# A change to a kernel

A Trainium2 kernel in raw Bass. Each change is traced through the code before it is run; then its result is given, and at the end why.

## The inputs

From the reference program:

~~~python
D_MODEL = 1024
BATCH = 1
SEQ = 1024
DEPTH = 1
D_MIX = D_MODEL
D_LRU = D_MIX // 2
D_SGU = D_MIX - D_LRU
LRU_HEADS = 8
LRU_HEAD_DIM = D_LRU // LRU_HEADS
CONV_WIDTH = 4
LRU_C = 8.0
SGU_HEADS = 8
SGU_HEAD_DIM = D_SGU // SGU_HEADS
CHUNK = 128
N_EXPERTS = 32
TOP_K = 4
D_EXPERT = D_MODEL
SWIGLU_ALPHA = 1.702
SWIGLU_LIMIT = 7.0
EXPERT_BLOCK = 128
EPS = 1e-6
kernel_name = 'hymba_style_rglru_sgu_moe_adaln_layer'
_drawn_inputs = setup_inputs
def setup_inputs(seed: int = 0) -> dict:
    key = jax.random.key(seed)
    ks = jax.random.split(key, 32)
    f32 = jnp.float32
    L = DEPTH
    def nrm(k, shape, scale):
        return jax.random.normal(k, shape, f32) * scale
    def gain(k, shape):
        return 1.0 + 0.1 * jax.random.normal(k, shape, f32)
    a0 = jax.random.uniform(ks[12], (L, D_LRU), f32, 0.9, 0.999)
    a_base = a0 ** (1.0 / LRU_C)
    lru_lambda = jnp.log(a_base) - jnp.log1p(-a_base)
    return {
        'x': nrm(ks[0], (BATCH, SEQ, D_MODEL), 1.0),
        'c': nrm(ks[1], (BATCH, D_MODEL), 1.0),
        'ada_w': nrm(ks[2], (L, D_MODEL, 6 * D_MODEL), 0.5 * D_MODEL ** -0.5),
        'ada_b': nrm(ks[3], (L, 6 * D_MODEL), 0.02),
        'norm1_g': gain(ks[4], (L, D_MODEL)),
        'w_in': nrm(ks[5], (L, D_MODEL, 2 * D_MIX), D_MODEL ** -0.5),
        'conv_w': nrm(ks[6], (L, CONV_WIDTH, D_LRU), CONV_WIDTH ** -0.5),
        'conv_b': nrm(ks[7], (L, D_LRU), 0.02),
        'lru_wr': nrm(ks[8], (L, LRU_HEADS, LRU_HEAD_DIM, LRU_HEAD_DIM), LRU_HEAD_DIM ** -0.5),
        'lru_br': nrm(ks[9], (L, D_LRU), 0.1),
        'lru_wi': nrm(ks[10], (L, LRU_HEADS, LRU_HEAD_DIM, LRU_HEAD_DIM), LRU_HEAD_DIM ** -0.5),
        'lru_bi': nrm(ks[11], (L, D_LRU), 0.1),
        'lru_lambda': lru_lambda,
        'sgu_ln_g': gain(ks[13], (L, D_SGU)),
        'sgu_ln_b': nrm(ks[14], (L, D_SGU), 0.02),
        'sgu_w': nrm(ks[15], (L, SGU_HEADS, CHUNK, CHUNK), 0.5 * CHUNK ** -0.5),
        'sgu_b': 1.0 + nrm(ks[16], (L, SGU_HEADS, CHUNK), 0.1),
        'gnorm_lru_g': gain(ks[17], (L, D_LRU)),
        'gnorm_sgu_g': gain(ks[18], (L, D_SGU)),
        'w_out': nrm(ks[19], (L, D_MIX, D_MODEL), D_MIX ** -0.5),
        'norm2_g': gain(ks[20], (L, D_MODEL)),
        'router_w': nrm(ks[21], (L, D_MODEL, N_EXPERTS), D_MODEL ** -0.5),
        'router_b': nrm(ks[22], (L, N_EXPERTS), 0.01),
        'exp_w_gu': nrm(ks[23], (L, N_EXPERTS, D_MODEL, 2 * D_EXPERT), D_MODEL ** -0.5),
        'exp_b_gu': nrm(ks[24], (L, N_EXPERTS, 2 * D_EXPERT), 0.02),
        'exp_w_down': nrm(ks[25], (L, N_EXPERTS, D_EXPERT, D_MODEL), D_EXPERT ** -0.5),
        'exp_b_down': nrm(ks[26], (L, N_EXPERTS, D_MODEL), 0.02),
        'final_g': gain(ks[27], (D_MODEL,)),
    }
def setup_inputs(seed=0):
    import zlib
    import numpy as np
    out = dict(_drawn_inputs(seed))
    spreads = {}
    factors = {'conv_b': 2.976,
     'lru_br': 7.272,
     'lru_bi': 4.824,
     'sgu_ln_g': 5.187,
     'sgu_ln_b': 50.203,
     'router_b': 4.954,
     'exp_b_gu': 8.0,
     'exp_b_down': 8.0,
     'sgu_b': 3.448}
    for name, (base, spread) in spreads.items():
        noise = np.random.default_rng([zlib.crc32(name.encode()), seed]).standard_normal(out[name].shape)
        drawn = base * np.exp(spread * noise) if base else spread * noise
        out[name] = __import__('jax').numpy.asarray(drawn.astype(out[name].dtype))
    for name, factor in factors.items():
        out[name] = (out[name] * factor).astype(out[name].dtype)
    return out
~~~

## The kernel

This version passes the check below. Parts that the changes do not touch are left out, as marked.

~~~python
from contextlib import ExitStack
import concourse.bass as bass
from concourse import mybir
F32 = mybir.dt.float32
BF16 = mybir.dt.bfloat16
I32 = mybir.dt.int32
ACT = mybir.ActivationFunctionType
ALU = mybir.AluOpType
AX = mybir.AxisListType
P = 128
D = 1024
S = 1024
KT = D // P
# ... lines 14 to 17 left out
NE = 32
TOPK = 4
SLOTS = 128
NB = S // SLOTS
UNIT = 32
UMAX = SLOTS // UNIT
MAX_ITEMS = NE + S * TOPK // SLOTS
MAX_UNITS = NE + S * TOPK // UNIT
ROUND = float(2 ** 23)
EPS = 1e-6
ALPHA = 1.702
LIMIT = 7.0
NEG = -3.0e38
TRASH = SLOTS
SEMW = 16
PARAM_ROWS = [("c", 8), ("norm1_g", 8), ("norm2_g", 8), ("conv_b", 4), ("lru_br", 4), ("lru_bi", 4),
              ("lru_lambda", 4), ("gnorm_lru_g", 4), ("gnorm_sgu_g", 4), ("conv_w", 16), ("ada_b", 48)]
ROW = {}
_n = 0
for _name, _rows in PARAM_ROWS:
    ROW[_name] = _n
    _n += _rows
NROWS = _n
SH1, SC1, G1, SH2, SC2, G2 = (8 * i for i in range(6))
DENSE = [("ada", 0), ("ada", 1), ("ada", 2), ("ada", 3), ("win", 0), ("ada", 4), ("ada", 5), ("win", 1),
         ("ada", 6), ("ada", 7), ("win", 2), ("ada", 8), ("ada", 9), ("win", 3), ("ada", 10), ("ada", 11),
         ("wout", 0), ("wout", 1)]
# ... lines 45 to 50 stand in the diff
WORD = 96
CUM_ITEMS, CUM_UNITS, EXPERT_AT = WORDS * WORD, WORDS * WORD + NE, WORDS * WORD + 2 * NE
KEY = 64.0
TABLE = MAX_ITEMS + 8
BIAS = 768
LISTS = MAX_ITEMS + 3
TURNED_AFTER = {3: (0, 1, 2), 4: (3,), 5: (4,), 6: (5,), 7: (7,)}
def bank_jobs():
    jobs = [("cols", 0, "dve")]
    jobs += [("mod", j, "dve") for j in range(4)]
    jobs += [("zT", (k, th), "dve" if k % 2 else "act") for th in range(2) for k in range(KT)]
    jobs += [("xa", (m, th), "dve") for m in range(CT) for th in range(2)]
    jobs += [("g1row", q, "dve") for q in range(2)]
    jobs += [("wm", q, "dve") for q in range(2)]
    def gates(ct):
        return [(g, (ct, th), "act") for g in ("rec", "inp") for th in range(2)]
    for ct in range(CT):
        jobs += [("ya", (ct, th), "act") for th in range(2)]
# ... lines 69 to 87 left out
    def turned(*tiles):
        return [("z2T", (t, half), "dve" if half else "act") for t in tiles for half in range(2)]
# ... lines 90 to 108 left out
JOB = {(name, i): n for n, (name, i, _) in enumerate(JOBS)}
# ... lines 110 to 118 left out
def build(nc, ins, out):
# ... lines 120 to 123 left out
    hs_rows = nc.dram_tensor("hs_rows", (S + TRASH, D), F32, kind="Internal").ap()
    shift_rows = nc.dram_tensor("shift_rows", (2, D), F32, kind="Internal").ap()
    acc_rows = nc.dram_tensor("acc_rows", (S + TRASH, D), F32, kind="Internal").ap()
    with ExitStack() as ctx:
        def sb(name, shape, dt=F32):
            return ctx.enter_context(nc.sbuf_tensor(name, shape, dt))
        def sem(name):
            return ctx.enter_context(nc.semaphore(name))
        big = sb("big", [P, 6, 4096])
        r1 = sb("r1", [P, 8192])
        r2 = sb("r2", [P, 16384])
        psum = ctx.enter_context(nc.psum_tensor("psum", [P, BANKS, BANK], F32))
        def ring(key):
            return big[:, DENSE_AT[key] % DENSE_SLOTS, :].rearrange("p (k n) -> p k n", k=8)
        lru_t = big[:, 4, :].rearrange("p (i n) -> p i n", i=4)
        s5 = big[:, 5, :]
# ... lines 140 to 157 left out
        zT = r1[:, :].rearrange("p (k n) -> p k n", k=KT)
        h_rows = r1[:, :].rearrange("p (t n) -> p t n", t=TT)
# ... lines 160 to 170 left out
        actT = r2[:, 3072:4096].rearrange("p (u k n) -> p u k n", u=UMAX, k=KT)
# ... lines 172 to 190 left out
        items_i = rt[0:1, 0:EXPERT_AT + NE].bitcast(I32)
        ident = sb("ident", [P, P])
        ones = sb("ones", [P, P])
        before = lru_t[:, 0, 0:P]
# ... lines 195 to 202 left out
        g1row = sb("g1row", [P, D])
# ... lines 204 to 236 left out
        final_g = big[:, SLOT_OF_PAIR[0], 0:D]
# ... lines 238 to 279 left out
        bias_in = sem("bias_in")
        router_scaled = sem("router_scaled")
        shift_summed = sem("shift_summed")
        h_half = sem("h_half")
        rank_filled = sem("rank_filled")
        slots_made = sem("slots_made")
        tables_made = sem("tables_made")
        items_filled = sem("items_filled")
        first_in = [sem(f"first_in{u}") for u in range(UMAX)]
        first_blocked = sem("first_blocked")
        first_made = [sem(f"first_made{c}") for c in range(2)]
        exp_made = sem("exp_made")
        top_made = sem("top_made")
        sel_made = sem("sel_made")
        rsum_made = sem("rsum_made")
        gates_made = sem("gates_made")
        places_made = sem("places_made")
# ... lines 297 to 303 stand in the diff
        idx_made = sem("idx_made")
        rows_in = sem("rows_in")
        may_start = sem("may_start")
        copy_made = sem("copy_made")
        rows_repeated = sem("rows_repeated")
        rows_taken = sem("rows_taken")
        z_blocked = sem("z_blocked")
        freed = [sem(f"freed{c}") for c in range(3)]
        z_made = [sem(f"z_made{c}") for c in range(2)]
        affine2_made = sem("affine2_made")
        shift_out = sem("shift_out")
        shift2_made = sem("shift2_made")
        gu_made = sem("gu_made")
        gate_biased = sem("gate_biased")
        lin_biased = sem("lin_biased")
        gate_made = sem("gate_made")
        lin_made = sem("lin_made")
# ... lines 321 to 332 left out
        fin_scaled = sem("fin_scaled")
        fin_made = sem("fin_made")
        stored = sem("stored")
        def item_value(eng, what, g, low, high):
            return eng.value_load(items_i[0:1, bass.ds(g + what * WORD, 1)], min_val=low, max_val=high)
        def item_count(eng):
            return eng.value_load(items_i[0:1, CUM_ITEMS + NE - 1:CUM_ITEMS + NE], min_val=NE, max_val=MAX_ITEMS)
        def by_units(eng, units, u, body):
            with eng.If_lt(units, u + 1):
                eng.nop()
            with eng.Else():
                body()
                eng.nop()
        def bank_of(n):
            return psum[:, n % BANKS, :]
        def wait_drained(eng, n):
            who, count = drained_by(n)
# ... lines 350 to 366 stand in the diff
            return w_down[bass.ds(e, 1)].rearrange("o (p k) n -> (o p) k n", k=KT)[:, 2 * (q - 8):2 * (q - 8) + 2, :]
        block = ctx.enter_context(nc.Block())
        @block.sync
        def _(sp_):
            for name, rows in PARAM_ROWS:
                src = ins[name]
                pat = {2: "a (r p) -> (a r) p", 3: "a w (r p) -> (a w r) p"}[len(src.shape)]
                sp_.dma_start(prow[ROW[name]:ROW[name] + rows, :], src.rearrange(pat, p=P)).then_inc(param_in, SEMW)
            for n, (kind, j) in enumerate(DENSE):
                if n == DENSE_SLOTS:
                    for t in range(TT):
                        sp_.dma_start(x_rows[:, t, :], x[t * P:(t + 1) * P, :]).then_inc(x_in[t], SEMW)
                if n >= DENSE_SLOTS:
                    old, i = DENSE[n - DENSE_SLOTS]
                    if old == "ada":
                        sp_.wait_ge(gemv_made, i + 1)
                    else:
                        last = ("v", TT - 1) if i == 3 else (("xa", "ya", "u")[i], (CT - 1, 1))
                        sp_.wait_ge(filled, JOB[last] + 1)
                w = {"ada": ada_w, "win": w_in, "wout": w_out}[kind]
                sp_.dma_start(ring((kind, j)), w[:, j * 512:(j + 1) * 512].rearrange("(k p) n -> p k n", p=P)
                              ).then_inc(dense_in[n % DENSE_SLOTS], SEMW)
# ... lines 389 to 396 stand in the diff
                    rows = bias_rows[32 * j:32 * j + 32, at:at + BIAS]
                    sp_.dma_start(rows[:, 0:512].rearrange("p (a n) -> p a n", a=2),
                                  ins["exp_b_gu"][0, bass.ds(e, 1), :].rearrange("o (a n) -> o a n", a=2)
                                  [:, :, 256 * j:256 * j + 256].broadcast_to([UNIT, 2, 256])).then_inc(bias_in, SEMW)
                    sp_.dma_start(rows[:, 512:768],
                                  ins["exp_b_down"][0, bass.ds(e, 1), 256 * j:256 * j + 256].broadcast_to([UNIT, 256])
                                  ).then_inc(bias_in, SEMW)
            for q in range(CHUNKS):
                if q == 0:
                    sp_.wait_ge(gemv_made, 12)
                if q == 4:
                    sp_.wait_ge(filled, JOB[("ssq", (1, 1))] + 1)
                if q == 6:
                    sp_.wait_ge(filled, JOB[("wo", (TT - 1, 1))] + 1)
                    sp_.wait_ge(hs_out, SEMW * (2 + TT))
                if q == 8:
                    for u in range(UMAX):
                        sp_.wait_ge(first_in[u], SEMW)
                    bias_in_rows(0, 0)
# ... lines 416 to 430 stand in the diff
                            used = sp_.value_load(items_i[0:1, CUM_UNITS + place - 2:CUM_UNITS + place - 1],
                                                  min_val=1, max_val=MAX_UNITS)
                            sp_.wait_ge(dn_drained, used)
                        bias_in_rows(e, place)
            total = item_count(sp_)
            sp_.wait_ge(freed[1], total)
            sp_.dma_start(final_g, ins["final_g"].rearrange("(a n) -> a n", a=1).broadcast_to([P, D])
                          ).then_inc(fing_in, SEMW)
            units = sp_.value_load(items_i[0:1, CUM_UNITS + NE - 1:CUM_UNITS + NE], min_val=NE, max_val=MAX_UNITS)
            sp_.wait_ge(acc_out, units * SEMW + SEMW * TT)
            for t in range(TT):
                sp_.dma_start(h_rows[:, t, :], acc_rows[t * P:(t + 1) * P, :]).then_inc(fin_in[t], SEMW)
            for t in range(TT):
                sp_.wait_ge(fin_made, t + 1)
                sp_.dma_start(out_rows[t * P:(t + 1) * P, :], h_rows[:, t, :]).then_inc(stored, SEMW)
            sp_.wait_ge(stored, SEMW * TT)
        @block.gpsimd
        def _(pool):
# ... lines 449 to 501 left out
            pool.dma_start(g1row[:, :], ins["ada_b"][0:1, 2 * D:3 * D].broadcast_to([P, D])).then_inc(rowpar_in, SEMW)
            pool.dma_start(rb_rows[:, :], ins["router_b"].broadcast_to([P, NE])).then_inc(rowpar_in, SEMW)
            for i in range(4):
                pool.dma_start(g2_rows[32 * i:32 * i + 32, :],
                               ins["ada_b"][0:1, 5 * D + 256 * i:5 * D + 256 * i + 256].broadcast_to([UNIT, 256])
# ... lines 507 to 539 left out
            def first_gather():
                pool.wait_ge(idx_made, 1)
                pool.sem_inc(may_start, 1)
                for u in range(UMAX):
                    pool.indirect_dma_start(z_quarters[:, u, :], None, hs_quarters,
                                            bass.IndirectOffsetOnAxis(ap=quarter_of[:, u:u + 1], axis=0)
                                            ).then_inc(first_in[u], SEMW)
            def gather(turn, step):
                pool.wait_ge(idx_made, turn + 1)
                pool.wait_ge(z_blocked, turn)
                pool.sem_inc(may_start, 1)
                step(pool.tensor_copy(gather_idx[:, :], quarter_of[:, bass.ds(turn * UMAX, UMAX)]))
                pool.sem_inc(may_start, 1)
                for u in range(UMAX):
                    pool.indirect_dma_start(z_quarters[:, u, :], None, hs_quarters,
                                            bass.IndirectOffsetOnAxis(ap=gather_idx[:, u:u + 1], axis=0)
                                            ).then_inc(rows_in, SEMW)
            def scatter(prior, u):
                pool.wait_ge(y_made, prior + (u + 1))
                pool.sem_inc(may_start, 1)
                pool.indirect_dma_start(acc_quarters, bass.IndirectOffsetOnAxis(ap=scatter_idx[:, u:u + 1], axis=0),
# ... lines 561 to 573 left out
            total = item_count(pool)
            base = chain[0]
            with pool.Fori(0, total) as g:
                count_ = [0]
                def step(ins_):
# ... lines 579 to 581 left out
                units = pool.to_reg(item_value(pool, IT_UNITS, g, 1, UMAX))
                prior = item_value(pool, IT_BEFORE, g, 0, MAX_UNITS)
                gather(g + 2, step)
                pool.wait_ge(acc_out, prior * SEMW + SEMW * TT)
                pool.sem_inc(may_start, 1)
                step(pool.tensor_copy(scatter_idx[:, :], quarter_of[:, bass.ds(g * UMAX, UMAX)]))
# ... lines 588 to 590 left out
                def scatter_2():
                    scatter(prior, 2)
                    by_units(pool, units, 3, scatter_3)
                def scatter_1():
                    scatter(prior, 1)
                    by_units(pool, units, 2, scatter_2)
                by_units(pool, units, 1, scatter_1)
            pool.wait_ge(rows_in, (total + 1) * (UMAX * SEMW))
        @block.scalar
        def _(act):
# ... lines 601 to 612 left out
            for t in range(TT):
                act.wait_ge(x_in[t], SEMW)
                link(act.activation(r1[:, 0:D], x_rows[:, t, :], ACT.Square, accum_out=ssum[:, t:t + 1]))
                act.activation(srt[:, t:t + 1], ssum[:, t:t + 1], ACT.Sqrt, bias=eps[:, 0:1], scale=1.0 / D
# ... lines 617 to 669 left out
            def variance_root(half):
                act.wait_ge(bn_made, half + 1)
                act.activation(srt[:, 4 * half:4 * half + 4], bn2[:, 4 * half:4 * half + 4, 1], ACT.Sqrt,
# ... lines 673 to 683 left out
            def norm_h(t):
# ... lines 685 to 690 left out
                act.activation(srt[:, t:t + 1], ssum[:, t:t + 1], ACT.Sqrt, bias=eps[:, 0:1], scale=1.0 / D
# ... lines 692 to 695 left out
            def turned(t):
# ... lines 697 to 699 left out
                at = (t % 4) * P
                act.activation(z2T[:, 0:4, at:at + P], b.rearrange("p (k n) -> p k n", k=4), ACT.Copy
# ... lines 702 to 712 left out
            def modulate(turn, half):
                act.wait_ge(z_blocked, turn + 1)
                for k in range(4 * half, 4 * half + 4):
                    ins_ = act.activation(izT[:, k, :].rearrange("p (u n) -> p u n", u=UMAX), z_blocks[:, :, k, :],
                                          ACT.Identity, bias=shift2[:, 1, k:k + 1], scale=shift2[:, 0, k:k + 1])
                ins_.then_inc(z_made[half], 1)
# ... lines 719 to 721 left out
            def modulate_first(half, u0, u1):
                for k in range(4 * half, 4 * half + 4):
# ... lines 724 to 729 left out
            for half in range(2):
                modulate_first(half, 0, 1).then_inc(first_made[half], 1)
            act.activation(srt[:, 0:1], eps[:, 0:1], ACT.Sigmoid)
            act.wait_ge(z_blocked, 1)
            for half in range(2):
                modulate_first(half, 1, UMAX).then_inc(z_made[half], 1)
            act.wait_ge(items_ready, 1)
            total = item_count(act)
            with act.Fori(0, total) as g:
                units = act.to_reg(item_value(act, IT_UNITS, g, 1, UMAX))
                prior = item_value(act, IT_BEFORE, g, 0, MAX_UNITS)
                act.wait_ge(freed[0], g + 1)
# ... lines 742 to 745 left out
                def sigmoid_2():
                    sigmoid(prior, 2)
                    by_units(act, units, 3, sigmoid_3)
                def sigmoid_1():
                    sigmoid(prior, 1)
                    by_units(act, units, 2, sigmoid_2)
                by_units(act, units, 1, sigmoid_1)
                act.wait_ge(freed[1], g + 1)
                modulate(g + 1, 1)
            for t in range(TT):
                act.wait_ge(fin_in[t], SEMW)
                act.activation(r2[:, t * D:(t + 1) * D], h_rows[:, t, :], ACT.Square, accum_out=ssum[:, t:t + 1]
                               ).then_inc(fin_sum, 1)
                act.wait_ge(fin_sum, t + 1)
                act.activation(srt[:, t:t + 1], ssum[:, t:t + 1], ACT.Sqrt, bias=eps[:, 0:1], scale=1.0 / D
                               ).then_inc(fin_root, 1)
        @block.tensor
        def _(pe):
# ... lines 764 to 782 left out
            def gate_2_row(q):
                b = open_bank("g2row", q)
                pe.wait_ge(gemv_made, 10 + q + 1)
                for i in range(2):
                    at = 32 * (2 * q + i)
                    last = pe.matmul(b[at:at + 32, 0:256], ones[:, 0:UNIT], gacc[:, q, 256 * i:256 * i + 256],
# ... lines 789 to 888 left out
            def turn_half(t, half):
                b = open_bank("z2T", (t, half))
                for k in range(4 * half, 4 * half + 4):
                    at = (k % 4) * P
                    last = pe.transpose(b[:, at:at + P], h_rows[:, t, k * P:(k + 1) * P], ident[:, :])
                last.then_inc(filled, 1)
            def turn_tile(t):
                pe.wait_ge(h_made, t + 1)
                for half in range(2):
                    turn_half(t, half)
            def logits(th):
                b = open_bank("lgT", th)
                for half in range(2):
                    wait_drained(pe, JOB[("z2T", (4 * th + 3, half))])
                    for k in range(4 * half, 4 * half + 4):
# ... lines 904 to 962 left out
            def make_list(n, release=None):
# ... lines 964 to 966 left out
                for t in range(TT):
                    values = first6[:, t, :] if isinstance(n, int) and n == 1 else cur6[:, t, :]
                    last = pe.matmul(psum[:, 6, 0:6], onehot[:, t, :], values,
                                     start=(t == 0), stop=(t == TT - 1), skip_group_check=True)
                    if t == 0 and release is not None:
                        last.then_inc(release, 1)
                last.then_inc(list_made, 1)
            def repeat_rows(n, release=None):
                pe.wait_ge(list_read, n)
                if not (isinstance(n, int) and n == 1):
                    pe.wait_ge(rows_taken, n - 1)
                for u in range(UMAX):
                    ins_ = pe.matmul(psum[:, 7, 6 * u:6 * u + 6], repeat[:, u, :, :].rearrange("p i n -> p (i n)"),
                                     lst_b, start=(u == 0), stop=True, skip_group_check=True)
                    if u == 0 and release is not None:
                        ins_.then_inc(release, 1)
                ins_.then_inc(rows_repeated, 1)
# ... lines 984 to 1008 stand in the diff
                                         start=(k == 0), stop=(k == KT - 1), skip_group_check=True)
                        if release is not None and k == 4 * half and j == 0:
                            last.then_inc(release, 1)
                    if between is not None:
# ... lines 1013 to 1029 stand in the diff
            pe.wait_ge(tables_made, 1)
            repeat_rows(1)
            def make_places():
                pe.wait_ge(places_made, 1)
                pe.matmul(psum[:, 5, 0:2 * NE], ones_b[0:NE, :], placed[0:NE, :], start=True, stop=True,
                          skip_group_check=True).then_inc(places_filled, 1)
            def make_items():
                pe.wait_ge(item_f_made, 1)
                for i in range(WORDS):
                    last = pe.matmul(psum[0:1, 5, i * WORD:i * WORD + TABLE], it_b[:, i:i + 1], ident_b[:, 0:TABLE],
# ... lines 1040 to 1068 stand in the diff
            repeat_rows(2)
            make_list(3)
            by_units(pe, units, 3, first_3a)
            repeat_rows(3, release=freed[0])
            by_units(pe, units, 1, first_1b)
            make_list(4)
# ... lines 1075 to 1123 stand in the diff
            def link(ins_):
                chain[0] += 1
                ins_.then_inc(dve_chain, 1)
                dve.wait_ge(dve_chain, chain[0])
            def take(name, i):
                n = JOB[(name, i)]
                dve.wait_ge(filled, n + 1)
                return bank_of(n)
            def col(name, i=0, n=1):
                return cols[:, ROW[name] + i:ROW[name] + i + n]
            b = take("cols", 0)
            dve.tensor_copy(cols[:, :], b[:, 0:NROWS]).then_inc(dve_drained, 1)
            dve.wait_ge(dve_drained, 1)
            link(dve.tensor_scalar(sp[:, 0, :], col("lru_lambda", 0, 4), -1.0, None, ALU.mult))
            dve.tensor_tensor(sp[:, 1, :], col("lru_lambda", 0, 4), sp[:, 0, :], ALU.max).then_inc(sp_exp, 1)
            def mod_products(j):
                n = DENSE_AT[("ada", j)]
                dve.wait_ge(dense_in[n % DENSE_SLOTS], SEMW * (n // DENSE_SLOTS + 1))
# ... lines 1142 to 1145 left out
                for k in range(1, KT):
                    ins_ = dve.scalar_tensor_tensor(out=a, in0=w[:, k, :], scalar=cact[:, k:k + 1], in1=a,
# ... lines 1148 to 1195 left out
            def conv(ct):
                w = [col("conv_w", 4 * j + ct) for j in range(4)]
                link(dve.tensor_scalar(lru_t[:, 0, :], xaT[:, ct, :], w[3], col("conv_b", ct), ALU.mult, ALU.add))
                for j in (1, 2, 3):
                    ins_ = dve.scalar_tensor_tensor(out=lru_t[:, 0, j:S], in0=xaT[:, ct, 0:S - j], scalar=w[3 - j],
# ... lines 1201 to 1234 left out
            def norm_heads(grp, th, src, gain):
                dve.wait_ge(act_drained, drained_by(JOB[("ssq", (grp, th))])[1])
                link(dve.reciprocal(xaT[:, 2 * grp + th, 512:1024], xaT[:, 2 * grp + th, 0:512]))
                for ct in range(CT):
                    ins_ = dve.scalar_tensor_tensor(
# ... lines 1240 to 1268 left out
            def normalise_v(half):
                for t in range(4 * half, 4 * half + 4):
# ... lines 1271 to 1276 left out
                dve.wait_ge(bn_root, half + 1)
                link(dve.reciprocal(rstd[:, 4 * half:4 * half + 4], srt[:, 4 * half:4 * half + 4]))
                for t in range(4 * half, 4 * half + 4):
                    dve.tensor_scalar(v_rows[:, t, :], v_rows[:, t, :], bn2[:, t, 0:1], rstd[:, t:t + 1],
                                      ALU.subtract, ALU.mult).then_inc(v_normed, 1)
            def gate_sgu(half):
                for t in range(4 * half, 4 * half + 4):
# ... lines 1284 to 1319 left out
            def turned(t):
                b = take("z2T", (t, 1))
                at = (t % 4) * P
                dve.tensor_copy(z2T[:, 4:8, at:at + P], b.rearrange("p (k n) -> p k n", k=4)).then_inc(dve_drained, 1)
# ... lines 1324 to 1389 left out
            def rows_here(n, step):
                dve.wait_ge(rows_repeated, n)
                step(dve.tensor_copy(rows6, psum[:, 7, 0:6 * UMAX].rearrange("p (u i) -> p u i", i=6)))
                dve.sem_inc(rows_taken, 1)
            def make_idx(turn, step):
                step(dve.scalar_tensor_tensor(out=row_t[:, 0, :], in0=rows6[:, :, 0], scalar=float(4 * P),
                                              in1=rows6[:, :, 1], op0=ALU.mult, op1=ALU.add))
                step(dve.scalar_tensor_tensor(out=row_t[:, 1, :], in0=rows6[:, :, 2], scalar=-1.0,
                                              in1=slot_quarter[:, 1, :], op0=ALU.add, op1=ALU.mult))
                dve.scalar_tensor_tensor(out=quarter_of[:, bass.ds(turn * UMAX, UMAX)], in0=row_t[:, 0, :],
                                         scalar=quarter[:, 0:1], in1=row_t[:, 1, :], op0=ALU.add, op1=ALU.add
                                         ).then_inc(idx_made, 1)
            def make_gates(turn, step):
                step(dve.tensor_tensor(row_t[:, 2, :], rows6[:, :, 4], rows6[:, :, 5], ALU.add))
                step(dve.tensor_tensor(gate_of[:, bass.ds(turn * UMAX, UMAX)], rows6[:, :, 3], row_t[:, 2, :], ALU.add))
            read_list(1)
            rows_here(1, link)
            make_idx(0, link)
# ... lines 1408 to 1419 left out
            def at_least_one(number, count, size):
                link(dve.tensor_scalar(number, count, 1.0 / size, 0.5 - 0.25 / size, ALU.mult, ALU.add))
# ... lines 1422 to 1484 left out
            link(dve.tensor_copy(items_i[0:1, CUM_ITEMS:CUM_ITEMS + NE], cum[0:1, :]))
            link(dve.tensor_copy(items_i[0:1, CUM_UNITS:CUM_UNITS + NE], cumu[0:1, :]))
            link(dve.tensor_copy(items_i[0:1, EXPERT_AT:EXPERT_AT + NE], at_place[0:1, NE:2 * NE]))
            dve.tensor_copy(items_i[0:1, 0:WORDS * WORD].rearrange("o (i g) -> o i g", i=WORDS)[:, :, 0:TABLE],
                            psum[0:1, 5, 0:WORDS * WORD].rearrange("o (i g) -> o i g", i=WORDS)[:, :, 0:TABLE]
                            ).then_inc(items_ready, 1)
            dve.wait_ge(items_ready, 1)
            def current(e):
                return dve.tensor_copy(cur6[:, :, :], gate_tab.rearrange("p e t i -> p (e t i)")
                                       [:, bass.ds(e * (TT * 6), TT * 6)].rearrange("p (t i) -> p t i", t=TT))
            def make_onehot(turn):
                start = item_value(dve, IT_START, turn, 0, (NB - 1) * UMAX)
                e = item_value(dve, IT_E, turn, 0, NE - 1)
                slots = iota_s[:, bass.ds(start * UNIT, SLOTS)]
                ranks = rank.rearrange("p t e -> p (t e)")[:, bass.DynSlice(e, TT, step=NE)]
# ... lines 1500 to 1502 left out
            def block_rows(turn):
                dve.wait_ge(rows_in, turn * (UMAX * SEMW))
                dve.wait_ge(z_made[0], turn)
                dve.wait_ge(z_made[1], turn)
# ... lines 1507 to 1513 left out
            rows_here(2, link)
            make_idx(1, link)
            make_gates(1, link)
            read_list(3)
            make_onehot(2)
            rows_here(3, link)
            make_gates(0, link)
            read_list(4)
            total = item_count(dve)
            base = chain[0]
            STEPS = 1 + TAKE_STEPS
            with dve.Fori(0, total) as g:
                count_ = [0]
                def step(ins_):
                    count_[0] += 1
                    ins_.then_inc(dve_chain, 1)
                    dve.wait_ge(dve_chain, g * STEPS + (base + count_[0]))
                units = dve.to_reg(item_value(dve, IT_UNITS, g, 1, UMAX))
                prior = item_value(dve, IT_BEFORE, g, 0, MAX_UNITS)
# ... lines 1533 to 1538 stand in the diff
                    dve.wait_ge(gu_made, prior + (u + 1))
                    dve.tensor_tensor(gate_u, psum[:, u, 0:256], bias_rows[:, bass.ds(bias_at, 256)], ALU.add
                                      ).then_inc(gate_biased, 1)
                    dve.scalar_tensor_tensor(out=lin_u, in0=psum[:, u, 256:512], scalar=1.0,
                                             in1=bias_rows[:, bass.ds(bias_at + 256, 256)], op0=ALU.add, op1=ALU.add
                                             ).then_inc(lin_biased, 1)
                    dve.wait_ge(gate_biased, prior + (u + 1))
                    dve.tensor_scalar(gate_u, gate_u, LIMIT, None, ALU.min).then_inc(gate_made, 1)
                    dve.wait_ge(lin_biased, prior + (u + 1))
                    dve.tensor_scalar(lin_u, lin_u, LIMIT + 1.0, 1.0 - LIMIT, ALU.min, ALU.max).then_inc(lin_made, 1)
                    dve.wait_ge(lin_made, prior + (u + 1))
                    dve.wait_ge(sig_made, prior + (u + 1))
                    dve.tensor_tensor(gsig_sb[:, u % 2, :], gate_u, sig_sb[:, u % 2, :], ALU.mult).then_inc(gsig_made, 1)
                    dve.wait_ge(gsig_made, prior + (u + 1))
                    dve.tensor_tensor(act_sb[:, u % 2, :], lin_u, gsig_sb[:, u % 2, :], ALU.mult).then_inc(act_made, 1)
                    dve.wait_ge(act_made, prior + (u + 1))
                    dve.transpose(actT[:, u, :, :], act_sb[:, u % 2, :].rearrange("p (n k) -> p k n", k=KT)).then_inc(at_made, 1)
                def result(u):
                    dve.wait_ge(dn_made, prior + (u + 1))
                    dve.tensor_tensor(y_sb[:, u, :], psum[:, 4 + u % 2, 0:256],
                                      bias_rows[:, bass.ds(bias_at + 512, 256)], ALU.add).then_inc(dn_drained, 1)
                    dve.wait_ge(dn_drained, prior + (u + 1))
                    dve.scalar_tensor_tensor(out=y_sb[:, u, :], in0=y_sb[:, u, :], scalar=gate_cur[:, u:u + 1],
                                             in1=g2_rows[:, :], op0=ALU.mult, op1=ALU.mult).then_inc(y_made, 1)
                dve.wait_ge(bias_in, place * (8 * SEMW) + 8 * SEMW)
                activate(0)
                def activate_3():
                    activate(3)
                def activate_2():
                    activate(2)
                    by_units(dve, units, 3, activate_3)
                def activate_1():
# ... lines 1571 to 1579 stand in the diff
                result(0)
                def result_3():
                    result(3)
                def result_2():
                    result(2)
                    by_units(dve, units, 3, result_3)
                def result_1():
                    result(1)
                    by_units(dve, units, 2, result_2)
                by_units(dve, units, 1, result_1)
                assert count_[0] == STEPS
            dve.wait_ge(fing_in, SEMW)
            for t in range(TT):
                dve.wait_ge(fin_root, t + 1)
                dve.reciprocal(rstd[:, t:t + 1], srt[:, t:t + 1]).then_inc(fin_rstd, 1)
                dve.wait_ge(fin_rstd, t + 1)
                dve.scalar_tensor_tensor(out=h_rows[:, t, :], in0=h_rows[:, t, :], scalar=rstd[:, t:t + 1],
                                         in1=final_g, op0=ALU.mult, op1=ALU.mult).then_inc(fin_made, 1)
# ... lines 1598 to 1600 left out
def kernel(**inputs):
# ... lines 1602 to 1611 left out
    out = nc.dram_tensor("out_dram", (1, S, D), _mybir.dt.float32, kind="ExternalOutput").ap()
# ... lines 1613 to 1615 left out
~~~

## The check

Each version is built for the chip and then run in the instruction-level simulator with its race detector on. The run must end, and the outputs must be finite and agree with the reference within bounds. A version can fail by a data race, a semaphore race, a deadlock, NaN or inf, wrong values, a read of memory that it has not written, or a refusal by the build. The simulator fills memory that was never written with NaN and refuses most reads of bytes that still belong to an earlier tile.

## Change 1, to the kernel above

~~~diff
--- before.py
+++ after.py
@@ -45,6 +45,7 @@
 DENSE_AT = {key: n for n, key in enumerate(DENSE)}
 DENSE_SLOTS = 4
 CHUNKS = 12
+THIRDS = 4
 SLOT_OF_PAIR = (2, 3, 4, 0, 1, 5)
 WORDS = 5
 IT_E, IT_START, IT_UNITS, IT_BEFORE, IT_PLACE = range(WORDS)
@@ -297,7 +298,7 @@
         places_filled = sem("places_filled")
         item_f_made = sem("item_f_made")
         items_ready = sem("items_ready")
-        w_arrived = [sem(f"w_arrived{q}") for q in range(CHUNKS)]
+        w_arrived = [[sem(f"w_arrived{q}_{turn}") for q in range(CHUNKS)] for turn in range(2)]
         hot_made = sem("hot_made")
         list_made = sem("list_made")
         list_read = sem("list_read")
@@ -350,17 +351,19 @@
             eng.wait_ge(act_drained if who == "act" else dve_drained, count)
         LAST_ACT = sum(j[2] == "act" for j in JOBS)
         LAST_DVE = sum(j[2] == "dve" for j in JOBS)
-        def gu_slab(k):
-            at = (k % 2) * 2048
-            return big[:, SLOT_OF_PAIR[k // 2], at:at + 2048]
-        def down_slab(f):
-            at = (f % 4) * D
-            return big[:, SLOT_OF_PAIR[4 + f // 4], at:at + D]
-        def chunk_tile(q):
-            if q < 8:
-                return gu_slab(q)
-            at = (q % 2) * 2048
-            return big[:, SLOT_OF_PAIR[q // 2], at:at + 2048].rearrange("p (k n) -> p k n", k=2)
+        def third_of(place, c):
+            return (3 * place + c) % THIRDS
+        def in_third(third, at, size):
+            if third == THIRDS - 1:
+                return r1[:, at:at + size]
+            return big[:, SLOT_OF_PAIR[2 * third + at // 4096], at % 4096:at % 4096 + size]
+        def gu_slab(place, k):
+            return in_third(third_of(place, k // 4), (k % 4) * 2048, 2048)
+        def down_slab(place, f):
+            return in_third(third_of(place, 2), f * D, D)
+        def chunk_tile(place, q):
+            tile = in_third(third_of(place, q // 4), (q % 4) * 2048, 2048)
+            return tile if q < 8 else tile.rearrange("p (k n) -> p k n", k=2)
         def chunk_source(e, q):
             if q < 8:
                 return w_gu[bass.ds(e, 1)].rearrange("o (p k) n -> k (o p) n", k=KT)[q]
@@ -389,8 +392,8 @@
             sp_.wait_ge(filled, JOB[("v", TT - 1)] + 1)
             for t in range(TT):
                 sp_.dma_start(h_rows[:, t, :], x[t * P:(t + 1) * P, :]).then_inc(xr_in[t], SEMW)
-            def load_chunk(e, q):
-                sp_.dma_start(chunk_tile(q), chunk_source(e, q)).then_inc(w_arrived[q], SEMW)
+            def load_chunk(place, e, q):
+                sp_.dma_start(chunk_tile(place, q), chunk_source(e, q)).then_inc(w_arrived[place % 2][q], SEMW)
             def bias_in_rows(e, place):
                 at = (place % 2) * BIAS
                 for j in range(4):
@@ -416,15 +419,22 @@
                 if q == 10:
                     sp_.wait_ge(gates_made, 1)
                     sp_.wait_ge(places_filled, 1)
-                load_chunk(0, q)
+                load_chunk(0, 0, q)
             sp_.wait_ge(items_ready, 1)
+            def items_until(place):
+                return sp_.value_load(items_i[0:1, CUM_ITEMS + place:CUM_ITEMS + place + 1], min_val=1, max_val=MAX_ITEMS)
+            done = None
             for place in range(1, NE):
                 e = sp_.value_load(items_i[0:1, EXPERT_AT + place:EXPERT_AT + place + 1], min_val=0, max_val=NE - 1)
-                done = sp_.value_load(items_i[0:1, CUM_ITEMS + place - 1:CUM_ITEMS + place], min_val=1, max_val=MAX_ITEMS)
+                done_before, done = done, items_until(place - 1)
                 for q in range(CHUNKS):
-                    if q % 4 == 0:
-                        sp_.wait_ge(freed[q // 4], done)
-                    load_chunk(e, q)
+                    if q == 0 and place >= 2:
+                        sp_.wait_ge(freed[2], done_before)
+                    if q == 4:
+                        sp_.wait_ge(freed[0], done)
+                    if q == 8:
+                        sp_.wait_ge(freed[1], done)
+                    load_chunk(place, e, q)
                     if q == 3:
                         sp_.wait_ge(bias_in, SEMW * 8 * place)
                         if place >= 2:
@@ -984,25 +994,30 @@
             loaded = [pe.alloc_register(f"loaded{i}") for i in range(3)]
             units = pe.alloc_register("units")
             before_ = pe.alloc_register("before_")
-            place = pe.alloc_register("place")
             arrived = pe.alloc_register("arrived")
+            first_item = pe.alloc_register("first_item")
+            next_item = pe.alloc_register("next_item")
             level = pe.alloc_register("level")
             def load_word(turn, i):
-                pe.reg_load(loaded[i], items_i[0:1, bass.ds(turn + (IT_PLACE, IT_UNITS, IT_BEFORE)[i] * WORD, 1)])
+                pe.reg_load(loaded[i], items_i[0:1, bass.ds(turn + (IT_UNITS, IT_BEFORE)[i] * WORD, 1)])
+            def load_end(place):
+                pe.reg_load(loaded[2], items_i[0:1, bass.ds(place + CUM_ITEMS, 1)])
             def begin_item():
-                pe.reg_alu(place, loaded[0], 0, ALU.max)
-                pe.reg_alu(units, loaded[1], 1, ALU.max)
-                pe.reg_alu(before_, loaded[2], 0, ALU.max)
-                pe.reg_mul(arrived, place, SEMW)
-                pe.reg_add(arrived, arrived, SEMW)
+                pe.reg_alu(units, loaded[0], 1, ALU.max)
+                pe.reg_alu(before_, loaded[1], 0, ALU.max)
+            def begin_place(at):
+                if at % 2 == 0:
+                    pe.reg_add(arrived, arrived, SEMW)
+                pe.reg_alu(first_item, next_item, 1, ALU.max)
+                pe.reg_alu(next_item, loaded[2], 1, ALU.max)
             def wait_unit(sem_, n):
                 pe.reg_add(level, before_, n)
                 pe.wait_ge(sem_, level)
-            def gate_and_linear(u, half, release=None, first=False, between=None):
+            def gate_and_linear(at, u, half, release=None, first=False, between=None):
                 for k in range(4 * half, 4 * half + 4):
                     if u == 0:
-                        pe.wait_ge(w_arrived[k], SEMW if first else arrived)
-                    rhs = gu_slab(k).rearrange("p (a n) -> p a n", a=2)
+                        pe.wait_ge(w_arrived[at % 2][k], SEMW if first else arrived)
+                    rhs = gu_slab(at, k).rearrange("p (a n) -> p a n", a=2)
                     for j in range(4):
                         last = pe.matmul(psum[32 * j:32 * j + 32, u, :].rearrange("p (a n) -> p a n", a=2),
                                          izT[:, k, u * UNIT:(u + 1) * UNIT], rhs[:, :, 256 * j:256 * j + 256],
@@ -1013,17 +1028,17 @@
                         between(k % 4)
                 if half == 1:
                     last.then_inc(gu_made, 1)
-            def down(u):
+            def down(at, u):
                 for f in range(KT):
                     if f == 0:
                         wait_unit(at_made, u + 1)
                         if u >= 2:
                             wait_unit(dn_drained, u - 1)
                     if u == 0 and f % 2 == 0:
-                        pe.wait_ge(w_arrived[8 + f // 2], arrived)
+                        pe.wait_ge(w_arrived[at % 2][8 + f // 2], arrived)
                     for i in range(4):
                         ins_ = pe.matmul(psum[32 * i:32 * i + 32, 4 + u % 2, 0:256],
-                                         actT[:, u, f, :], down_slab(f)[:, 256 * i:256 * i + 256],
+                                         actT[:, u, f, :], down_slab(at, f)[:, 256 * i:256 * i + 256],
                                          start=(f == 0), stop=(f == KT - 1), skip_group_check=True)
                 ins_.then_inc(dn_made, 1)
             make_list(1)
@@ -1040,29 +1055,32 @@
                                      start=(i == 0), stop=True, skip_group_check=True)
                 last.then_inc(items_filled, 1)
             pe.wait_ge(first_made[0], 1)
-            gate_and_linear(0, 0, first=True, between=lambda k: make_places() if k == 0 else None)
+            gate_and_linear(0, 0, 0, first=True, between=lambda k: make_places() if k == 0 else None)
             pe.wait_ge(first_made[1], 1)
-            gate_and_linear(0, 1, first=True, between=lambda k: make_items() if k == 2 else None)
+            gate_and_linear(0, 0, 1, first=True, between=lambda k: make_items() if k == 2 else None)
             pe.wait_ge(items_ready, 1)
-            for i in range(3):
+            for i in range(2):
                 load_word(0, i)
             begin_item()
-            for i in range(3):
+            for i in range(2):
                 load_word(1, i)
+            pe.reg_load(next_item, items_i[0:1, CUM_ITEMS:CUM_ITEMS + 1])
+            load_end(1)
+            pe.reg_mov(arrived, SEMW)
             for half in range(2):
                 pe.wait_ge(z_made[half], 1)
             def first_1a():
-                gate_and_linear(1, 0)
+                gate_and_linear(0, 1, 0)
             def first_1b():
-                gate_and_linear(1, 1)
+                gate_and_linear(0, 1, 1)
             def first_2a():
-                gate_and_linear(2, 0)
+                gate_and_linear(0, 2, 0)
             def first_2b():
-                gate_and_linear(2, 1)
+                gate_and_linear(0, 2, 1)
             def first_3a():
-                gate_and_linear(3, 0)
+                gate_and_linear(0, 3, 0)
             def first_3b():
-                gate_and_linear(3, 1)
+                gate_and_linear(0, 3, 1)
             by_units(pe, units, 1, first_1a)
             make_list(2)
             by_units(pe, units, 2, first_2a)
@@ -1075,49 +1093,61 @@
             by_units(pe, units, 2, first_2b)
             repeat_rows(4)
             by_units(pe, units, 3, first_3b)
-            total = item_count(pe)
-            last_item = pe.snap(total - 1)
-            def gate_and_linear_of(g):
+            def gate_and_linear_of(at, g, place):
+                def words(k):
+                    if k < 2:
+                        load_word(g + 1, k)
+                    if k == 2:
+                        load_end(place + 1)
                 pe.wait_ge(z_made[0], g + 1)
-                gate_and_linear(0, 0)
+                gate_and_linear(at, 0, 0)
                 def first_3():
-                    gate_and_linear(3, 0)
+                    gate_and_linear(at, 3, 0)
                 def first_2():
-                    gate_and_linear(2, 0)
+                    gate_and_linear(at, 2, 0)
                     by_units(pe, units, 3, first_3)
                 def first_1():
-                    gate_and_linear(1, 0)
+                    gate_and_linear(at, 1, 0)
                     by_units(pe, units, 2, first_2)
                 by_units(pe, units, 1, first_1)
                 pe.wait_ge(z_made[1], g + 1)
-                gate_and_linear(0, 1, release=freed[0], between=lambda k: load_word(g + 1, k) if k < 3 else None)
+                gate_and_linear(at, 0, 1, release=freed[0], between=words)
                 def second_3():
-                    gate_and_linear(3, 1)
+                    gate_and_linear(at, 3, 1)
                 def second_2():
-                    gate_and_linear(2, 1)
+                    gate_and_linear(at, 2, 1)
                     by_units(pe, units, 3, second_3)
                 def second_1():
-                    gate_and_linear(1, 1)
+                    gate_and_linear(at, 1, 1)
                     by_units(pe, units, 2, second_2)
                 by_units(pe, units, 1, second_1)
-            def down_of(g):
+            def down_of(at, g):
                 make_list(g + 5, release=freed[1])
-                down(0)
+                down(at, 0)
                 def down_3():
-                    down(3)
+                    down(at, 3)
                 def down_2():
-                    down(2)
+                    down(at, 2)
                     by_units(pe, units, 3, down_3)
                 def down_1():
-                    down(1)
+                    down(at, 1)
                     by_units(pe, units, 2, down_2)
                 by_units(pe, units, 1, down_1)
                 repeat_rows(g + 5, release=freed[2])
-            with pe.Fori(0, last_item) as g:
-                down_of(g)
-                begin_item()
-                gate_and_linear_of(g + 1)
-            down_of(last_item)
+            def items_of(at, start, place):
+                with pe.Fori(start, next_item) as g:
+                    begin_item()
+                    gate_and_linear_of(at, g, place)
+                    down_of(at, g)
+            down_of(0, 0)
+            items_of(0, 1, 0)
+            with pe.Fori(0, (NE - 4) // THIRDS) as i:
+                for at in range(1, THIRDS + 1):
+                    begin_place(at)
+                    items_of(at, first_item, i * THIRDS + at)
+            for place in range(NE - 3, NE):
+                begin_place(place)
+                items_of(place, first_item, place)
         @block.vector
         def _(dve):
             chain = [0]
@@ -1533,6 +1563,9 @@
                 place = item_value(dve, IT_PLACE, g, 0, NE - 1)
                 bias_at = dve.snap((place % 2) * BIAS)
                 block_rows(g + 1)
+                rows_here(g + 4, step)
+                make_idx(g + 2, step)
+                make_gates(g + 2, step)
                 make_onehot(g + 3)
                 def activate(u):
                     gate_u, lin_u = gate_sb[:, u % 2, :], lin_sb[:, u % 2, :]
@@ -1571,9 +1604,6 @@
                     activate(1)
                     by_units(dve, units, 2, activate_2)
                 by_units(dve, units, 1, activate_1)
-                rows_here(g + 4, step)
-                make_idx(g + 2, step)
-                make_gates(g + 2, step)
                 read_list(g + 5)
                 step(dve.tensor_copy(gate_cur, gate_of[:, bass.ds(g * UMAX, UMAX)]))
                 dve.wait_ge(acc_out, prior * SEMW + SEMW * TT)
~~~

### Trace

1. Hunks in order.
 - `THIRDS = 4`: a constant.
 - `w_arrived`: two sets of 12 semaphores, 12 more than before.
 - `third_of`, `in_third`, `gu_slab`, `down_slab`, `chunk_tile`: weight areas become four thirds, the fourth being `r1`.
 - `load_chunk`: target and semaphore follow `place`.
 - SP loop: the waits on `freed[...]` are changed.
 - PE registers: `place` goes; `first_item`, `next_item` and `load_end` come.
 - `gate_and_linear`, `down`: take `at`.
 - PE prologue: calls with `at` 0, loads of `next_item` and `loaded[2]`, and `arrived` = 16.
 - PE main loop: split by place, with four bodies in an outer loop and three in a tail.
 - DVE: `rows_here(g + 4, step)`, `make_idx` and `make_gates` move ahead of `make_onehot` and `activate`.

2. Geometry. One third is 4 chunks * 2048 = 8192 floats, and `r1` is `[P, 8192]`. For third 0, `at // 4096` gives pairs 0 and 1, so slots 2 and 3. Third 1 gives slots 4 and 0, and third 2 gives slots 1 and 5. For place 0, chunk 5 goes to third 1 at offset 2048, which is pair 2, slot 4, as in the old code. Down slab f=7 sits at 7168 in third 2: pair 5, offset 3072, the same bytes as before. Place 0 therefore keeps its addresses. No slab crosses 4096, since 2048 and 1024 both divide it.

3. Reuse of thirds. With n = 3*place + c the area is n % 4, and the previous owner is n-4.
 - Place 1: n = 3, 4, 5, thirds 3, 0, 1. Place 2: 2, 3, 0. Place 3: 1, 2, 3. Place 31: n = 93, 94, 95, thirds 1, 2, 3.
 - c=0: the owner is c=2 of place-2. The code waits `freed[2], done_before`, where `done_before` is the `done` loaded one trip earlier, CUM of place-2. At place 2 it is `items_until(0)`, as required.
 - c=1: the owner is c=0 of place-1; `freed[0], done`.
 - c=2: the owner is c=1 of place-1; `freed[1], done`.
 Do the increments mean what is needed? `freed[0]` sits on the first k=4 matmul of unit 0, after every half-0 matmul of the item. `freed[1]` sits on the first `make_list` matmul, after half 1. `freed[2]` sits on the first `repeat_rows` matmul, after all `down` calls. The Trainium skill's TensorE page says matmuls start and end in program order, so each increment covers the earlier reads. Item 0 gives its `freed[0]` in `repeat_rows(3, release=freed[0])`, after the `first_*a` calls. The three counts reach g+1 after item g.

4. First load into `r1`, place 1, q 0 to 3: no `freed` wait, only `wait_ge(items_ready, 1)` and the waits of place 0. Who still reads `h_rows`?
 - PE transposes: they feed the logits, gates, places and items that end in `items_ready`, so they are finished.
 - Stores to `hs_rows`: if they read `h_rows`, `wait_ge(hs_out, SEMW * (2 + TT))` stands at q == 6 of place 0, and the full count means landed.
 - The TT first stores counted by `acc_out`: SP has no wait on that semaphore before this load. Their source and any earlier wait on them are in left-out lines. If they read `h_rows` and nothing on the path to `items_ready` waits for them, this may be a race. The printed lines neither show nor exclude that.
 Routing buffers laid over `r1` would also be in left-out lines. The passing code reloads `h_rows` behind `acc_out` alone, while the last `repeat_rows` may still run, which suggests that its tables lie elsewhere.

5. End of `r1`. Place 31 reads its down weights from third 3 = `r1`. SP reloads `h_rows` after `wait_ge(acc_out, units * SEMW + SEMW * TT)`; every scatter follows `y_made`, which follows `dn_made`, so those reads have ended. `final_g` is third 0, whose last owner is n=92, the down weights of place 30. `freed[1]` at `total` comes after the last item's half 1, so place 30 is long finished.

6. Arrival counts. Place 0: set 0 at 16. Place 1: set 1 at 16, `arrived` kept. Place 2: `at % 2 == 0`, so 32. Place 3: 32. Place 4: 48, the third load on set 0. Then `at` = 1 for place 5, 48, the third load on set 1. Place 28 gives 240; 29: 240; 30: 256; 31: 256, the sixteenth load on set 1. The counts agree. Can loads of p and p+2 fill one wait together? The c=0 load of p+2 waits for `freed[2]` at the end of p, and the other two wait for place p+1. PE had already met p's waits. Two DMAs are never in flight on one semaphore.

7. Which place does each body serve? `(NE - 4) // THIRDS` = 7 trips, places i*4+at: 1 to 28. Since at ≡ place mod 4, `third_of(at, c)` equals that of the place, and the parity agrees too. The tail covers 29, 30 and 31 with their true numbers. That makes 31 places plus place 0.

8. Item bounds. `next_item` = CUM[0], `loaded[2]` = CUM[1]. `items_of(0, 1, 0)` runs 1 to CUM[0]-1, possibly no trips when expert 0 has one item. That rests on `Fori` testing before its body; the Trainium skill does not say. `begin_place(1)` gives first = CUM[0] and next = CUM[1]. Within place p, `load_end(place + 1)` loads CUM[p+1] for the next `begin_place`. At place 31 it reads word `CUM_ITEMS + 32`, the first units word, which is written, inside `items_i` and unused. `next_item` does not change inside its loop. Words for g+1 load after `begin_item` of g has copied them, and item 1's words are loaded before the loop. `Fori` now takes plain registers; no printed line shows that refused.

9. PE order. Old: down(g), begin, gate(g+1), with a final down. New: down(0), then begin, gate(g), down(g). The same stream, so PSUM banks 0 to 3, 4 and 5, 6, and 7 keep their guards; `down` still waits `at_made` per unit before the next gates overwrite bank u.

10. DVE move. Can `rows_here(g + 4)` before `activate` block? At g=0 it needs `repeat_rows(4)`, issued in the prologue, whose `list_read` 4 comes from `read_list(4)` ahead of the loop. At g=1 it needs `repeat_rows(5)` at the end of down(0); `read_list(5)` and the activations of item 0 ran in DVE trip 0, and PE asks only for `dn_drained` of earlier units. The middle and last trips have the same shape. No cycle.
 Data: `read_list(g + 5)` still follows the observed `rows_repeated` g+4, so the list is not overwritten under PE. `rows_taken` is raised after the stepped copy has completed. `step` counts stay equal per trip; the waits use position, so the move does not disturb them. Pool reads the indices only after `idx_made`.

11. Bias. SP still waits `bias_in` and then `dn_drained` at CUM_UNITS of place-2, before it overwrites that parity. Those units need only weights already issued, so loading earlier creates no cycle. PE waits for place p only after SP can issue it: c=0 needs place p-2, c=1 and c=2 need place p-1.

12. Weighing. No printed line yields a certain fault. The riskiest new access is the first weight load into `r1`, closed for the printed readers by `items_ready` and `hs_out`, with the first `acc_rows` stores left open. After it come a zero-trip loop and register bounds in `Fori`. Third rotation, arrival counts and the moved DVE block all close. The forecast is that the version passes, with a race on `r1` as the main alternative.

Verdict before the run: it passes the check (chance of passing: 66 in 100).

### Result

The version passed the check.

## Why change 1 passed

A near version failed with a semaphore race:

~~~text
SemaphoreRace: SP (I-287) increments semaphore 183:w_arrived0 from 32 to 48 and is not ordered after PE (I-6828)'s wait for it >= 32, which can be met by SP (I-165) (incremented it to 32) and also by this update: on hardware the wait may pass after either.
~~~

From that version to this one:

~~~diff
--- before.py
+++ after.py
@@ -299,5 +299,5 @@
         item_f_made = sem("item_f_made")
         items_ready = sem("items_ready")
-        w_arrived = [sem(f"w_arrived{q}") for q in range(CHUNKS)]
+        w_arrived = [[sem(f"w_arrived{q}_{turn}") for q in range(CHUNKS)] for turn in range(2)]
         hot_made = sem("hot_made")
         list_made = sem("list_made")
@@ -394,5 +394,5 @@
                 sp_.dma_start(h_rows[:, t, :], x[t * P:(t + 1) * P, :]).then_inc(xr_in[t], SEMW)
             def load_chunk(place, e, q):
-                sp_.dma_start(chunk_tile(place, q), chunk_source(e, q)).then_inc(w_arrived[q], SEMW)
+                sp_.dma_start(chunk_tile(place, q), chunk_source(e, q)).then_inc(w_arrived[place % 2][q], SEMW)
             def bias_in_rows(e, place):
                 at = (place % 2) * BIAS
@@ -1006,6 +1006,7 @@
                 pe.reg_alu(units, loaded[0], 1, ALU.max)
                 pe.reg_alu(before_, loaded[1], 0, ALU.max)
-            def begin_place():
-                pe.reg_add(arrived, arrived, SEMW)
+            def begin_place(at):
+                if at % 2 == 0:
+                    pe.reg_add(arrived, arrived, SEMW)
                 pe.reg_alu(first_item, next_item, 1, ALU.max)
                 pe.reg_alu(next_item, loaded[2], 1, ALU.max)
@@ -1016,5 +1017,5 @@
                 for k in range(4 * half, 4 * half + 4):
                     if u == 0:
-                        pe.wait_ge(w_arrived[k], SEMW if first else arrived)
+                        pe.wait_ge(w_arrived[at % 2][k], SEMW if first else arrived)
                     rhs = gu_slab(at, k).rearrange("p (a n) -> p a n", a=2)
                     for j in range(4):
@@ -1035,5 +1036,5 @@
                             wait_unit(dn_drained, u - 1)
                     if u == 0 and f % 2 == 0:
-                        pe.wait_ge(w_arrived[8 + f // 2], arrived)
+                        pe.wait_ge(w_arrived[at % 2][8 + f // 2], arrived)
                     for i in range(4):
                         ins_ = pe.matmul(psum[32 * i:32 * i + 32, 4 + u % 2, 0:256],
@@ -1143,8 +1144,8 @@
             with pe.Fori(0, (NE - 4) // THIRDS) as i:
                 for at in range(1, THIRDS + 1):
-                    begin_place()
+                    begin_place(at)
                     items_of(at, first_item, i * THIRDS + at)
             for place in range(NE - 3, NE):
-                begin_place()
+                begin_place(place)
                 items_of(place, first_item, place)
         @block.vector
~~~

The easiest place to break is the arrival count. A place's first four chunks are now loaded one place early, behind `sp_.wait_ge(freed[2], done_before)`, which only says that place-2 has ended.

In the near version all places shared `w_arrived[q]`. Place 2's chunk 0 could then be issued once place 0 was done, while PE's wait for place 1, `>= 32`, was not yet met. That is the message's pair: the update from 32 to 48 is not ordered after the wait for 32.

Here `w_arrived[place % 2][q]` sends places 1 and 2 to different semaphores. The next increment of place p's chunk 0 semaphore is place p+2's load. It waits for `freed[2]` at the end of place p, which PE raises after passing its waits for p. Chunks 4 to 11 of p+2 wait for items of p+1. `if at % 2 == 0` raises `arrived` once per pair, so it matches each set.

The deciding rule is the message's, for a semaphore that only DMAs raise: an increment that a `>=` wait did not count must be ordered after that wait or after the increments that the wait counted. The Trainium skill's DMA page gives the chip's reason: two DMAs in flight on one semaphore can fill a count before the first has landed. The chip was not run.

The trace in hindsight. The forecast was right. Step 6 decided it, with step 3: the sets hold 16, 16, 32, 32, 48, 48 up to 256, and p+2's loads follow PE's waits for p. Step 4 has a false phrase, "reloads `h_rows` behind `acc_out` alone": `sp_.wait_ge(freed[1], total)` also stands before that reload. Its inference about the last `repeat_rows` survives, because `freed[1]` is raised before it. Step 4's layout of `r1` and its `acc_out` stores rested on left-out lines. The pass settles, for the simulator, the doubt about the first load into `r1` and that the build takes register bounds in `Fori`. Whether this input gave expert 0 only one item is not printed. Step 12 ranked `r1` above the arrival count, where the near version broke.

To carry over. When a load is moved ahead of the consumer's wait for the previous load, check that the semaphore's next increment is ordered after that wait or after the increments that the wait counts, not only that the target buffer is free. If it is not, alternate semaphores and recount the thresholds per set.
